# A change to a kernel

A Trainium2 kernel in raw Bass. Each change is traced through the code before it is run; then its result is given, and at the end why.

## The inputs

From the reference program:

~~~python
D_MODEL = 2048
BATCH = 1
SEQ = 256
DEPTH = 2
N_MIXERS = 2
GRID_W = 64
NORM_EPS = 1e-6
MLSTM_HEADS = 4
MLSTM_V_DIM = D_MODEL // MLSTM_HEADS
MLSTM_QK_DIM = MLSTM_V_DIM // 2
MLSTM_CHUNK = 128
MLSTM_F_BIAS_LO = 3.0
MLSTM_F_BIAS_HI = 6.0
MLSTM_IN = 2 * MLSTM_HEADS * MLSTM_QK_DIM + 2 * MLSTM_HEADS * MLSTM_V_DIM + 4 * MLSTM_HEADS
ATTN_HEAD_DIM = 128
ATTN_Q_HEADS = D_MODEL // ATTN_HEAD_DIM
ATTN_KV_HEADS = 4
ATTN_GROUPS = ATTN_Q_HEADS // ATTN_KV_HEADS
ATTN_Q_BLOCK = 128
ROPE_THETA = 10000.0
ATTN_IN = (ATTN_Q_HEADS + 2 * ATTN_KV_HEADS) * ATTN_HEAD_DIM
PEER_HEADS = 8
PEER_N_KEYS = 128
PEER_EXPERTS = PEER_N_KEYS ** 2
PEER_TOPK = 16
PEER_QUERY_DIM = 256
PEER_HALF = PEER_QUERY_DIM // 2
PEER_TOKEN_BLOCK = 128
PEER_V_SCALE = PEER_HEADS ** -0.5
kernel_name = "hybrid_mlstm_axialgqa_peer_encoder"
_drawn_inputs = setup_inputs
def setup_inputs(seed: int = 0) -> dict:
    key = jax.random.key(seed)
    ks = jax.random.split(key, 17)
    n_a = (DEPTH + N_MIXERS - 1) // N_MIXERS
    n_b = DEPTH // N_MIXERS
    f32 = jnp.float32
    nrm = lambda k, shape, scale: jax.random.normal(k, shape, f32) * scale
    gain = lambda k, shape: 1.0 + 0.05 * jax.random.normal(k, shape, f32)
    nq = ATTN_Q_HEADS * ATTN_HEAD_DIM
    f_bias = jnp.linspace(MLSTM_F_BIAS_LO, MLSTM_F_BIAS_HI, MLSTM_HEADS, dtype=f32)
    base = jnp.array([0.0, 1.0, 0.0, 1.0], f32)[:, None] * f_bias[None, :]
    return {
        'x': nrm(ks[0], (BATCH, SEQ, D_MODEL), 1.0),
        'ln_mix': gain(ks[1], (DEPTH, D_MODEL)),
        'ln_ffn': gain(ks[2], (DEPTH, D_MODEL)),
        'mlstm_w_in': nrm(ks[3], (n_a, D_MODEL, MLSTM_IN), D_MODEL ** -0.5),
        'mlstm_gate_bias': base[None] + nrm(ks[4], (n_a, 4, MLSTM_HEADS), 0.1),
        'mlstm_head_norm': gain(ks[5], (n_a, MLSTM_HEADS, MLSTM_V_DIM)),
        'mlstm_w_out': nrm(ks[6], (n_a, MLSTM_HEADS * MLSTM_V_DIM, D_MODEL), (MLSTM_HEADS * MLSTM_V_DIM) ** -0.5),
        'attn_w_in': nrm(ks[7], (n_b, D_MODEL, ATTN_IN), D_MODEL ** -0.5),
        'attn_q_norm': gain(ks[8], (n_b, ATTN_HEAD_DIM)),
        'attn_k_norm': gain(ks[9], (n_b, ATTN_HEAD_DIM)),
        'attn_w_out': nrm(ks[10], (n_b, nq, D_MODEL), nq ** -0.5),
        'peer_wq': nrm(ks[11], (DEPTH, D_MODEL, PEER_HEADS * PEER_QUERY_DIM), D_MODEL ** -0.5),
        'peer_k1': nrm(ks[12], (DEPTH, PEER_N_KEYS, PEER_HALF), PEER_HALF ** -0.5),
        'peer_k2': nrm(ks[13], (DEPTH, PEER_N_KEYS, PEER_HALF), PEER_HALF ** -0.5),
        'peer_u': nrm(ks[14], (DEPTH, PEER_EXPERTS, D_MODEL), D_MODEL ** -0.5),
        'peer_v': nrm(ks[15], (DEPTH, PEER_EXPERTS, D_MODEL), PEER_V_SCALE),
    }
def setup_inputs(seed=0):
    import zlib
    import numpy as np
    out = dict(_drawn_inputs(seed))
    spreads = {}
    factors = {'attn_q_norm': 4.857, 'attn_k_norm': 4.643}
    for name, (base, spread) in spreads.items():
        noise = np.random.default_rng([zlib.crc32(name.encode()), seed]).standard_normal(out[name].shape)
        drawn = base * np.exp(spread * noise) if base else spread * noise
        out[name] = __import__('jax').numpy.asarray(drawn.astype(out[name].dtype))
    for name, factor in factors.items():
        out[name] = (out[name] * factor).astype(out[name].dtype)
    return out
~~~

## The kernel

This version passes the check below. Parts that the changes do not touch are left out, as marked.

~~~python
import concourse.bass as bass
from concourse import mybir
from contextlib import ExitStack
import numpy as np
F32 = mybir.dt.float32
F32R = mybir.dt.float32r
U32 = mybir.dt.uint32
ALU = mybir.AluOpType
ACT = mybir.ActivationFunctionType
AX = mybir.AxisListType
P = 128
GRID_W = 64
# ... lines 13 to 17 left out
C_ID, C_IOTA, C_POW = 0, 128, 144
# ... lines 19 to 21 left out
M_TRI, M_ONES, M_MASK = 0, 256, 384
M_SEL = M_MASK + 4 * 256
# ... lines 24 to 56 left out
    def did(self, ins):
        self.n += 1
        ins.then_inc(self.sem, 1)
        return self.loop + self.n
    def need(self, count):
        self.eng.wait_ge(self.sem, count)
def trunk_kernel(nc, consts, x, ln_mix, ln_ffn, m_w_in, m_gate_bias, m_head_norm, m_w_out,
                 a_w_in, a_q_norm, a_k_norm, a_w_out, wq, k1T, k2T, uv_tab, out):
    D = x.shape[-1]
    KT = D // P
    NB = x.shape[1] // P
    T = NB * P
    M_HEADS, M_V = m_head_norm.shape[1:]
    M_QK = M_V // 2
    NQK, NV = M_HEADS * M_QK, M_HEADS * M_V
# ... lines 72 to 74 left out
    HEADS = wq.shape[1]
    TOPK = 16
    CH = 512
    QK = KT // 4
    SLOT = QK * CH
    NUV = NDIAG = 6
    RING = 2 * NUV
    UNITS = NB * HEADS
    assert SLOT == D and NB == 2 and T == 256 and M_V == CH and DH == P
    with ExitStack() as ctx:
        def sb(name, cols, dt=F32, rows=P):
# ... lines 86 to 90 left out
        def parts_in(name, cols, host, at=0):
# ... lines 92 to 95 left out
        shared = sb("shared", 3072)
        x_sb = sb("x_sb", NB * D)
        actT_sb = sb_placed("actT_sb", KT * T)
        ring_sb = sb_placed("ring_sb", RING * SLOT)
        arena = sb("arena", 3 * NB * D)
        gain = sb("gain", D)
# ... lines 102 to 106 left out
        ident = const[:, C_ID:C_ID + P]
# ... lines 108 to 111 left out
        ring = [ring_sb[:, s * SLOT:(s + 1) * SLOT] for s in range(RING)]
# ... lines 113 to 126 left out
        banks = [ctx.enter_context(nc.psum_tensor(f"bank{i}", [P, CH], F32)) for i in range(8)]
        acc, trb, mis = banks[0:4], banks[4:6], banks[6:8]
# ... lines 129 to 131 left out
        dve_done, act_done = sem("dve_done"), sem("act_done")
        ssq_ready, ms_ready, rstd_ready, xn_ready = sem("ssq_ready"), sem("ms_ready"), sem("rstd_ready"), sem("xn_ready")
        tr_full = [sem("tr_full_act"), sem("tr_full_dve")]
# ... lines 135 to 141 left out
        acc_out = sem("acc_out")
# ... lines 143 to 145 left out
        a_ready, bc_full, bc_used = sem("a_ready"), sem("bc_full"), sem("bc_used")
        negm_ready, en_ready, decay_ready = sem("negm_ready"), sem("en_ready"), sem("decay_ready")
        s_full, s_used, p_ready = sem("s_full"), sem("s_used"), sem("p_ready")
        h_full, h_out, msh_ready, rh_ready, h_ready = (sem(n) for n in ("h_full", "h_out", "msh_ready", "rh_ready", "h_ready"))
# ... lines 150 to 158 left out
        bank_done = sem("bank_done")
        tanh_in, tanh_out, w_ready, diag_ready = sem("tanh_in"), sem("tanh_out"), sem("w_ready"), sem("diag_ready")
        x_out, stored = sem("x_out"), sem("stored")
        mproj = arena[:, :].rearrange("p (b n) -> p b n", b=NB)
        m_v = mproj[:, :, 2 * NQK:2 * NQK + NV]
        m_o = mproj[:, :, 2 * NQK + NV:2 * NQK + 2 * NV]
        m_h = mproj[:, :, 0:NV]
# ... lines 166 to 178 stand in the diff
        a_sq = arena[:, 4096:5120]
        a_t1 = arena[:, 5120:6144].rearrange("p (b h d) -> p b h d", b=NB, d=DH)
        a_t2 = arena[:, 6144:7168].rearrange("p (b h d) -> p b h d", b=NB, d=DH)
        a_qT = arena[:, 7168:11264].rearrange("p (k t) -> p k t", t=T)
        a_gcos, a_gsin = ([[shared[:, m * 512 + (2 * i + b) * P:m * 512 + (2 * i + b + 1) * P] for b in range(NB)]
                           for i in range(2)] for m in range(2))
        a_kT = ring[10][:, 0:A_KV * T].rearrange("p (k t) -> p k t", t=T)
        a_P = [ring[11][:, i * 512:(i + 1) * 512].rearrange("p (b s) -> p b s", b=NB) for i in range(2)]
        a_PT = [ring[11][:, 1024 + i * 512:1024 + (i + 1) * 512].rearrange("p (s t) -> p s t", s=NB) for i in range(2)]
        a_mx, a_nmx, a_sum, a_rs = (sb(f"a_stat{i}", 4) for i in range(4))
        q_ssq, q_ms, q_r = sb("q_ssq", 8), sb("q_ms", 8), sb("q_r", 40)
        def q_scale(n, b, h=None):
            at = 8 * n + 4 * b
            return q_r[:, at:at + 4] if h is None else q_r[:, at + h:at + h + 1]
        scores = actT_sb[:, :]
# ... lines 194 to 196 left out
        def tile(cols, dt=F32):
            taken[0] += cols
            assert taken[0] <= 2560
            t = shared[:, taken[0] - cols:taken[0]]
            return t.bitcast(dt) if dt is not F32 else t
# ... lines 202 to 211 left out
        u_slot, v_slot = ring[0::2], ring[1::2]
# ... lines 213 to 220 left out
        GR = {}
# ... lines 222 to 232 left out
        def wait_bank(pe, g):
            if g >= 2:
                pe.wait_ge(tr_out[g % 2], g // 2)
        def wait_groups(eng, first, n):
            for par in range(2):
                last = max((g for g in range(first, first + n) if g % 2 == par), default=None)
                if last is not None:
                    eng.wait_ge(tr_out[par], last // 2 + 1)
        def copy_group(eng, copy, g, dst, cols=512, rows=P):
            eng.wait_ge(tr_full[g % 2], g // 2 + 1)
            src = trb[g % 2][0:rows, 0:cols]
            if len(dst.shape) == 3:
                src = src.rearrange("p (k t) -> p k t", t=dst.shape[2])
            copy(dst, src).then_inc(tr_out[g % 2], 1)
# ... lines 247 to 255 left out
        def hi_groups(act, copy, name, groups):
            for g in groups:
                at = GR[name] + g
                act.wait_ge(tr_full[at % 2], at // 2 + 1)
                copy(norm_dst(g, actT_hi), trb[at % 2][:, :].rearrange("p (k t) -> p k t", t=P)).then_inc(tr_hi, 1)
        def lo_groups(dve, name, groups):
            for g in groups:
                at = GR[name] + g
                dve.wait_ge(tr_hi, SPLIT[name] + g + 1)
                nc.vector.tensor_tensor(norm_dst(g, actT_lo), trb[at % 2][:, :].rearrange("p (k t) -> p k t", t=P),
                                        norm_dst(g, actT_hi).bitcast(F32), ALU.subtract).then_inc(tr_out[at % 2], 1)
        def hi_weights(act, c, quarters):
            for j in quarters:
                act.wait_ge(w_landed[j], c * 16 + 16)
                nc.scalar.copy(w_hi_of[j], ring[j]).then_inc(w_hi, 1)
        def lo_weights(eng, ops, c, quarters):
            for j in quarters:
                eng.wait_ge(w_hi, c * 4 + (j + 1))
                ops.tensor_tensor(w_lo_of[j], ring[j], w_hi_of[j].bitcast(F32), ALU.subtract).then_inc(w_lo[j], 1)
        def qkT_dst(g):
            return m_qkT[:, 2 * g:2 * g + 2, :]
# ... lines 277 to 287 left out
        def settle(eng):
            eng.sem_inc(waits_passed["pool" if eng is pool_engine[0] else "dve"], 1)
# ... lines 290 to 292 left out
        def _(sp):
            sp.dma_start(xb[0], x[0, 0:P, :]).then_inc(x_in[0], 16)
            sp.dma_start(const[:, :], consts[:, 0:C_KEPT]).then_inc(consts_in, 16)
            sp.dma_start(gain[:, :], ln_mix[0].partition_broadcast(P)).then_inc(gain_in, 16)
            sp.dma_start(xb[1], x[0, P:2 * P, :]).then_inc(x_in[1], 16)
            def load_chunks(w, first, n, column=0, skip=0):
                with sp.Fori(skip, n) as c:
                    for j in range(4):
                        sp.wait_ge(w_used, c * 4 + (4 * first + j + 1))
                        src = w[j * CH:(j + 1) * CH, bass.ds(c * CH + column * CH, CH)]
                        sp.dma_start(ring[j].rearrange("p (k n) -> p k n", n=CH),
                                     src.rearrange("(k p) n -> p k n", p=P)).then_inc(w_landed[j], 16)
            def load_queries(l):
# ... lines 306 to 310 left out
                rows = wq.rearrange("l h p n -> (l h p) n")
                def load(h, slots=wq_slot, landed=wq_landed):
                    for i in range(2):
                        sp.dma_start(slots[i].rearrange("p k n -> p (k n)"),
                                     rows[bass.ds(h * P + l * HEADS * P, P), i * SLOT:(i + 1) * SLOT]).then_inc(landed[i], 16)
# ... lines 316 to 328 left out
            sp.wait_ge(h_ready, 8)
# ... lines 330 to 345 left out
        def _(pool):
# ... lines 347 to 355 left out
            def gathers(l):
                quarters = 4 + 4 * (M_CHUNKS if l == 0 else ALL_CHUNKS)
                for u in range(UNITS):
                    gu, par = l * UNITS + u, u % 2
                    pool.wait_ge(idx_ready, gu + 1)
                    nc.gpsimd.tensor_copy(idx_cur[par][:, :], idx_next[:, :]).then_inc(idx_taken, 1)
                    pool.wait_ge(idx_taken, gu + 1)
                    for k in range(TOPK):
# ... lines 364 to 369 left out
                        at = slot_of(gu, k)
                        nc.gpsimd.indirect_dma_start(
                            out=uv_slot[at], out_offset=None, in_=uv_rows,
                            in_offset=bass.IndirectOffsetOnAxis(ap=idx_cur[par][:, k:k + 1], axis=0),
                        ).then_inc(uv_landed[at], 16)
            def lo_chunks(first, end):
# ... lines 376 to 386 stand in the diff
            lo_weights(pool, nc.gpsimd, 16, [2, 3])
            for n in range(5):
                pool.wait_ge(msq_ready, n + 1)
                rsqrt_of(q_r[:, 8 * n:8 * n + 8], q_ms[:, :], 8).then_inc(rq_ready, 1)
            norm(3, [0])
            gathers(1)
        @block.scalar
        def _(act):
            st = Steps(act, act_done)
            copy = nc.scalar.copy
            act.sem_inc(acc_out, 4)
            gains = [ln_mix[0], m_head_norm[0].rearrange("h v -> (h v)"), ln_ffn[0], ln_mix[1], ln_ffn[1]]
            def load_gain(i):
                act.dma_start(gain[:, :], gains[i].partition_broadcast(P)).then_inc(gain_in, 16)
            def square(s, b):
# ... lines 402 to 405 left out
                nc.scalar.activation(xn[b], xb[b], ACT.Square, accum_out=ssq[:, b:b + 1]).then_inc(ssq_ready, 1)
            def square_part(l, c, b):
                n = 8 * l + 2 * c + b
                act.wait_ge(acc_out, 4 + 2 * (M_CHUNKS if l == 0 else ALL_CHUNKS) - 8 + 2 * c + b + 1)
                if n:
                    act.wait_ge(ssq4_ready, n)
                nc.scalar.activation(sq_junk, xb[b][:, c * CH:(c + 1) * CH], ACT.Square,
                                     accum_out=ssq4[:, 4 * b + c:4 * b + c + 1]).then_inc(ssq4_ready, 1)
            def output_chunks(l, first):
                for c in range(3):
                    for b in range(NB):
                        square_part(l, c, b)
                    hi_weights(act, first + c + 1, [3])
                    if c < 2:
                        hi_weights(act, first + c + 2, [0])
                        copy_y(act, copy, l, c, 1)
                        hi_weights(act, first + c + 2, [1, 2])
# ... lines 423 to 431 stand in the diff
                    else:
                        act.wait_ge(w_used, c * 4 + 8)
                    nc.scalar.activation(dst[:, b, bass.ds(pair * (2 * CH) + par * CH, CH)],
                                         acc[2 * par + b][:, :], func).then_inc(acc_out, 1)
            def project(dst, c0, c1, func=ACT.Copy):
                with act.Fori(c0 // 2, c1 // 2) as pair:
                    for par in range(2):
                        project_chunk(dst, pair, par, func)
            for b in range(NB):
                square(0, b)
            act.dma_start(shared[:, 0:M_ALL], consts[:, C_KEPT:C_ALL]).then_inc(shared_in, 16)
            hi_weights(act, 0, [0])
            hi_groups(act, copy, "n0", range(0, 4))
            hi_weights(act, 0, [1])
            hi_groups(act, copy, "n0", range(4, 8))
            hi_weights(act, 0, [2])
            act.wait_ge(xn_ready, 2)
            load_gain(1)
            project_chunk(mproj, 0, 0)
            act.wait_ge(wg_in, 32)
            copy(w_gate_hi[:, :], w_gate[:, :]).then_inc(wg_hi, 1)
            project_chunk(mproj, 0, 1)
# ... lines 454 to 464 stand in the diff
            for i in range(16):
# ... lines 466 to 485 stand in the diff
            output_chunks(0, 12)
            def peer(l):
                def router_query(h, blocks=slice(0, NB)):
                    n = h + (l * (HEADS + 1) + 1) if blocks != slice(0, 1) else l * (HEADS + 1)
                    lo, hi = blocks.start, blocks.stop
                    act.wait_ge(rq_full, n + 1)
                    q_t = [t.rearrange("p (s t) -> p s t", s=2)[:, :, lo * P:hi * P] for t in (q_T[:, :], mis[0][:, :])]
                    nc.scalar.copy(*q_t).then_inc(rq_out, 1)
                def router_scores(h, blocks=slice(0, NB)):
# ... lines 495 to 498 left out
                    for b in range(lo, hi):
                        dst = scur[:, :] if (h, hi) == (0, 1) else scores_bh[:, b, h * (2 * P):(h + 1) * (2 * P)]
                        last = nc.scalar.activation(dst, mis[1][:, b * 2 * P:(b + 1) * 2 * P], ACT.Copy,
                                                    scale=rstd[:, b:b + 1])
                    last.then_inc(sc_out, 1)
                def gate_exp(gu):
                    act.wait_ge(top_ready, gu + 1)
                    nc.scalar.activation(g_exp[:, :], c_top[:, :], ACT.Exp, bias=negmax[:, :],
                                         accum_out=g_sum[:, :]).then_inc(gexp_ready, 1)
                def unit(u):
                    gu = l * UNITS + u
                    head = scored_head(u)
                    for k in range(TOPK):
# ... lines 512 to 517 left out
                        nc.scalar.activation(diag[slot_of(gu, k)][:, :], ident, ACT.Copy,
                                             scale=e_w[:, k:k + 1]).then_inc(diag_ready, 1)
                        if head is not None and k == QUERY_COPY_AT:
                            router_query(head)
                        if head is not None and k == SCORES_COPY_AT:
                            router_scores(head)
                def results(b):
                    for n in range(4):
# ... lines 526 to 529 left out
                        nc.scalar.copy(xb[b][:, n * CH:(n + 1) * CH], acc[n][:, :]).then_inc(x_out, 1)
# ... lines 531 to 562 left out
            def square_heads(c, n):
                if n:
                    act.wait_ge(msq_ready, n)
                for b in range(NB):
# ... lines 567 to 570 left out
                    nc.scalar.activation(a_sq[:, b * CH:(b + 1) * CH], acc[2 * (c % 2) + b][:, :],
                                         ACT.Square).then_inc(sq_ready, 1)
# ... lines 573 to 585 left out
            for b in range(NB):
                nc.scalar.copy(a_v[:, b, :], acc[2 + b][:, :]).then_inc(acc_out, 1)
# ... lines 588 to 590 left out
            for c in range(3):
# ... lines 592 to 594 left out
                hi_weights(act, 20 + c, [2])
                square_heads(19 + c, 2 + c)
            for h in range(A_HEADS + 2):
                if h < A_HEADS:
                    act.wait_ge(amax_ready, h + 1)
                    if h >= 2:
                        act.wait_ge(tr_full[apt(h - 2) % 2], apt(h - 2) // 2 + 1)
                    for b in range(NB):
                        nc.scalar.activation(a_P[h % 2][:, b, :], mis[h % 2][:, b * T:(b + 1) * T], ACT.Exp,
                                             bias=a_nmx[:, 2 * (h % 2) + b:2 * (h % 2) + b + 1],
                                             scale=q_scale(1 + h // 4, b, h % 4),
                                             accum_out=a_sum[:, 2 * (h % 2) + b:2 * (h % 2) + b + 1]).then_inc(ap_ready, 1)
                if 1 <= h <= A_HEADS and apt(h - 1) % 2 == 0:
                    if h >= 3:
                        act.wait_ge(o_full, h - 2)
                    copy_group(act, copy, apt(h - 1), a_PT[(h - 1) % 2])
                if h >= 2:
                    act.wait_ge(o_full, h - 1)
                    nc.scalar.copy(actT_hi[:, h - 2, :], acc[(h - 2) % 4][:, 0:T]).then_inc(o_hi, 1)
                if h == 4:
                    copy_queries(3)
                    hi_weights(act, 22, [3])
            hi_weights(act, 23, range(3))
# ... lines 618 to 620 left out
        def _(pe):
            mm, tp = nc.tensor.matmul, nc.tensor.transpose
# ... lines 623 to 625 left out
            def norm(s, name, b):
                pe.wait_ge(xn_ready, 2 * s + b + 1)
                transposes(name, xn[b], b)
            def transposed_group(name, src, g):
                at, q = GR[name] + g, g % 4
                wait_bank(pe, at)
                for i in range(4):
# ... lines 633 to 645 stand in the diff
                    if b == 0:
                        pe.wait_ge(w_lo[j], c + 1)
                    for k in range(QK):
                        x_hi, x_lo = (t[:, QK * j + k, b * P:(b + 1) * P] for t in (actT_hi, actT_lo))
                        w_hi_k, w_lo_k = (t[j][:, k * CH:(k + 1) * CH] for t in (w_hi_of, w_lo_of))
                        for i, (xp, wp) in enumerate(((x_hi, w_hi_k), (x_hi, w_lo_k), (x_lo, w_hi_k))):
                            last = mm(acc[2 * par + b][:, :], xp, wp, start=(j == 0 and k == 0 and i == 0),
                                      stop=(j == 3 and k == QK - 1 and i == 2), skip_group_check=True)
                    if b == 1:
                        last.then_inc(w_used, 1)
                    elif j == 3:
                        last.then_inc(first_full, 1)
                def by_quarters(c, par):
                    for j in range(4):
                        for b in range(NB):
                            quarter(c, par, b, j)
                        if after is not None:
                            after(c, j)
                def by_blocks(c):
                    for b, j in ((0, 0), (0, 1), (0, 2), (0, 3), (1, 0), (1, 1), (1, 2), (1, 3)):
                        quarter(c, c % 2, b, j)
                        within(b, j)
                if second is not None:
                    for b, j in ((0, 0), (0, 1), (1, 0), (1, 1), (0, 2), (1, 2), (0, 3), (1, 3)):
# ... lines 670 to 675 stand in the diff
                if after is not None:
                    for c in range(first, stop):
                        by_quarters(c, c % 2)
                elif first < stop:
                    with pe.Fori(first // 2, stop // 2) as pair:
                        for par in range(2):
                            by_quarters(pair * 2 + par, par)
                if within is not None:
                    by_quarters(end - 2, 0)
                    by_blocks(end - 1)
            ROUTER_PARTS = [(side, half) for side in range(2) for half in range(2)]
            def router(l, h, parts):
                for side, half in parts:
                    if side == 0:
                        pe.wait_ge(wq_landed[half], h * 16 + l * (HEADS - 1) * 16)
                    for k in range(8 * half, 8 * half + 8):
                        last = mm(mis[0][:, side * T:(side + 1) * T], wq_slot[half][:, k % 8, side * P:(side + 1) * P],
# ... lines 693 to 695 left out
            def first_router(l, b, chunks):
# ... lines 697 to 699 left out
                for side in range(2):
                    for k in range(4 * chunks[0], 4 * chunks[-1] + 4):
                        last = mm(mis[0][:, side * T + b * P:side * T + (b + 1) * P],
# ... lines 703 to 706 left out
            def y_transposes(l, c, b):
# ... lines 708 to 710 left out
                for i in range(4):
                    f = 4 * c + i
                    last = tp(trb[at % 2][:, i * P:(i + 1) * P], xn[b][:, f * P:(f + 1) * P], ident)
                last.then_inc(tr_full[at % 2], 1)
# ... lines 715 to 723 left out
            def y_behind(l, first):
                def after(c, j):
                    if c > first and j == 1:
                        for b in range(NB):
                            y_transposes(l, c - first - 1, b)
                return after
            def last_chunk(l):
                def within(b, j):
                    if (b, j) == (0, 1):
                        y_transposes(l, 2, 0)
                    elif (b, j) == (0, 2):
                        first_router(l, 0, (0, 1))
                    elif (b, j) == (0, 3):
                        first_router(l, 0, (2,))
                        y_transposes(l, 3, 0)
                        first_router(l, 0, (3,))
                        pe.wait_ge(keys_in, 32 * (l + 1))
                        router_scores(l, 0, (0,))
                    elif (b, j) == (1, 0):
                        y_transposes(l, 2, 1)
                return within
            norm(0, "n0", 0)
            project(0, 2, second=lambda: norm(0, "n0", 1))
            pe.wait_ge(wg_lo, 1)
            for k in range(KT):
                parts = ((w_gate_hi, actT_hi), (w_gate_lo, actT_hi), (w_gate_hi, actT_lo))
                for i, (wp, xp) in enumerate(parts):
                    last = mm(mis[0][0:16, 0:T], wp[:, k * 16:(k + 1) * 16], xp[:, k, :],
# ... lines 752 to 754 left out
            for b in range(NB):
                last = tp(mis[1][:, b * 16:(b + 1) * 16], gatesT[:, b * P:(b + 1) * P], const[0:16, C_ID:C_ID + 16])
            last.then_inc(gates_full, 1)
            project(2, 4)
            pe.wait_ge(shared_in, 16)
            pe.wait_ge(ls_ready, 1)
            for b in range(NB):
                for d in range(2):
                    o = mis[1][:, b * 8 + d * 4:b * 8 + d * 4 + 4]
                    both = b == (1 if d == 0 else 0)
                    last = mm(o, tri[d], gls[:, b * 8 + d * 4:b * 8 + d * 4 + 4], start=True, stop=not both)
# ... lines 766 to 791 stand in the diff
                if i >= 2:
                    pe.wait_ge(s_used, 2 * (i - 1))
                elif i == 0:
                    pe.wait_ge(bc_used, 16)
                for d in range(M_QK // P):
# ... lines 797 to 826 stand in the diff
                        mm(acc[n][:, :], ident, xb[b][:, n * CH:(n + 1) * CH], start=True, stop=False,
                           skip_group_check=True)
                def unit(u):
                    gu, end = l * UNITS + u, u % HEADS == HEADS - 1
                    for k in range(TOPK):
                        if k in queries_at(u):
                            head, part = queries_at(u)[k]
                            router(l, head, parts=[ROUTER_PARTS[part]])
                        if scored_head(u) is not None and k == SCORES_AT:
# ... lines 836 to 839 left out
                        for n in range(4):
                            last = mm(acc[n][:, :], diag[slot_of(gu, k)][:, :], v_slot[at][:, n * CH:(n + 1) * CH],
                                      start=False, stop=end and k == TOPK - 1, skip_group_check=True)
                            if end and k == TOPK - 1 and n < 3:
# ... lines 844 to 862 left out
            def transposed_heads(at, src):
                wait_bank(pe, at)
                for i in range(4):
                    head, b = i // 2, i % 2
                    last = tp(trb[at % 2][:, i * P:(i + 1) * P], src[:, b, head * P:(head + 1) * P], ident)
                last.then_inc(tr_full[at % 2], 1)
# ... lines 869 to 880 left out
            wait_groups(pe, GR["akT"], 8)
# ... lines 882 to 890 left out
            pe.wait_ge(acc_out, 4 + 2 * 21)
            for h in range(A_HEADS + 1):
                if h + 2 < A_HEADS:
                    a_scores(h + 2)
                if h == 4:
                    transposed_queries(3)
                    wait_groups(pe, GR["aqT_last"], 2)
                if h < A_HEADS:
# ... lines 899 to 904 left out
                    last.then_inc(tr_full[g % 2], 1)
                if h >= 1:
# ... lines 907 to 910 left out
                    elif o >= 2:
                        pe.wait_ge(acc_out, 4 + 2 * 21 + o - 1)
# ... lines 913 to 921 left out
        def _(dve):
            v = nc.vector
            st = Steps(dve, dve_done)
            did, need = st.did, st.need
            copy = v.tensor_copy
# ... lines 927 to 997 left out
            def add_output(first, l, split=None):
                stage, gain_no = 2 * l + 1, 2 * l + 2
                def add_part(c, b):
                    if b == 0:
                        dve.wait_ge(first_full, first + c + 1)
                    else:
                        dve.wait_ge(w_used, 4 + 4 * (first + c) + 4)
                    cols = slice(c * CH, (c + 1) * CH)
                    v.tensor_tensor(xb[b][:, cols], acc[2 * (c % 2) + b][:, :], xb[b][:, cols], ALU.add).then_inc(acc_out, 1)
                    dve.wait_ge(acc_out, 4 + 2 * (first + c) + b + 1)
                    v.tensor_tensor(xn[b][:, cols], xb[b][:, cols], gain[:, cols], ALU.mult).then_inc(y_ready, 1)
# ... lines 1009 to 1045 left out
            copy(gatesT[:, :], mis[0][0:16, 0:T]).then_inc(gT_ready, 1)
# ... lines 1047 to 1072 left out
            v.tensor_tensor(w4(ga), g_i, w4(mis[1]), ALU.subtract).then_inc(a_ready, 1)
            for g in range(8):
                if (GR["qk"] + g) % 2:
                    copy_group(dve, copy, GR["qk"] + g, qkT_dst(g))
            dve.wait_ge(shared_in, 16)
            for i in range(8):
                dve.wait_ge(bc_full, i + 1)
                for b in range(NB):
                    mask = shared[:, M_MASK + (2 * (i // 4) + b) * 256:M_MASK + (2 * (i // 4) + b + 1) * 256]
                    v.tensor_tensor_reduce(m_D(2 * i + b), mis[i % 2][:, 0:T], mask, 1.0, 0.0, ALU.add,
                                           ALU.max, m_M[:, 2 * i + b:2 * i + b + 1]).then_inc(bc_used, 1)
            dve.wait_ge(bc_used, 16)
            did(v.tensor_scalar(m_negM[:, :], m_M[:, :], -1.0, None, ALU.mult))
            need(st.n)
# ... lines 1087 to 1089 left out
            for i in range(8):
                head, b = i // 2, i % 2
                dve.wait_ge(s_full, i + 1)
                for d in range(2):
                    k = (d * M_HEADS + head) * 2 + b
                    dve.wait_ge(decay_ready, k + 1)
                    v.tensor_tensor_reduce(m_D(k), mis[i % 2][:, 0:T], m_D(k), M_QK ** -0.5, 0.0,
# ... lines 1097 to 1103 left out
            for i in range(8):
                did(v.tensor_scalar(m_D(i), m_D(i), m_rr[:, i:i + 1], None, ALU.mult))
            for i in range(8):
                need(st.n - 7 + i)
                v.scalar_tensor_tensor(out=m_D(i), in0=m_D(8 + i), scalar=m_rr[:, 8 + i:9 + i],
                                       in1=m_D(i), op0=ALU.mult, op1=ALU.add).then_inc(p_ready, 1)
            for h in range(M_HEADS):
# ... lines 1111 to 1138 stand in the diff
                    gu, b, more = l * UNITS + u, u // HEADS, u < UNITS - 1
                    need(st.n)
                    if gu:
                        dve.wait_ge(w_ready, gu * TOPK)
                    need(did(v.tensor_scalar(gate_cur[:, :], gate_next[:, :], 0.5, None, ALU.mult)))
                    def expert(k):
                        at, c = slot_of(gu, k), slice(k, k + 1)
# ... lines 1146 to 1160 left out
                    for k in range(TOPK):
# ... lines 1162 to 1164 left out
                        if more and k == values_at:
                            head = min(u + 1, HEADS - 1)
                            pairs = side_top(l, u + 1, l * (HEADS + 1) + head + 2)
# ... lines 1168 to 1201 left out
            def rotate_products(c, n, b, i):
# ... lines 1203 to 1210 left out
                v.tensor_tensor(t2[:, :, :, 1], x2[:, :, :, 0],
                                s2[:, :, 1].unsqueeze(1).to_broadcast([P, HC, 64]), ALU.mult).then_inc(acc_out, 1)
                return st.n
            def rotate_sums(c, at, dst, is_key):
                for b in range(NB):
                    need(at[b])
                    dve.wait_ge(acc_out, 4 + 2 * c + b + 1)
# ... lines 1218 to 1336 left out
~~~

## The check

Each version is built for the chip and then run in the instruction-level simulator with its race detector on. The run must end, and the outputs must be finite and agree with the reference within bounds. A version can fail by a data race, a semaphore race, a deadlock, NaN or inf, wrong values, a read of memory that it has not written, or a refusal by the build. The simulator fills memory that was never written with NaN and refuses most reads of bytes that still belong to an earlier tile.

## Change 1, to the kernel above

~~~diff
--- before.py
+++ after.py
@@ -166,13 +166,17 @@
         m_qkT = ring_sb[:, 10 * SLOT:12 * SLOT].rearrange("p (k t) -> p k t", t=T)
         def m_D(u):
             return mproj[:, u // 8, (u % 8) * T:(u % 8 + 1) * T]
-        m_PT = actT_sb[:, 0:M_HEADS * 2 * T].rearrange("p (h s t) -> p h s t", h=M_HEADS, s=NB)
+        m_PT = ring[11].rearrange("p (h s t) -> p h s t", h=M_HEADS, s=NB)
         g_sb, gf, ge, gd, gr, gz, gz2, gp = (sb(f"gate{i}", 32) for i in range(8))
         gls, ga, gB = sb("gls", 16), sb("ga", 16), sb("gB", 16)
         aT = sb("aT", T, rows=8)
         m_M, m_negM, m_nm, m_en, m_den, m_dn, m_rr = (sb(f"m_stat{i}", 16) for i in range(7))
         h_ssq, h_ms, h_r = sb("h_ssq", 8), sb("h_ms", 8), sb("h_r", 8)
         h_junk = ring[10][:, 0:CH]
+        h_bank = [acc[0], acc[1], mis[0], mis[1]]
+        H_ORDER = [(b, h) for b in range(NB) for h in range(M_HEADS - 1)] + [(b, M_HEADS - 1) for b in range(NB)]
+        def h_count(g):
+            return H_ORDER.index((g // 4, g % 4)) + 1
         a_k = arena[:, 0:1024].rearrange("p (b n) -> p b n", b=NB)
         a_v = arena[:, 1024:2048].rearrange("p (b n) -> p b n", b=NB)
         a_q = [arena[:, 2048 + i * 1024:3072 + i * 1024].rearrange("p (b n) -> p b n", b=NB) for i in range(2)]
@@ -376,11 +380,11 @@
                 with pool.Fori(first, end) as c:
                     lo_weights(pool, nc.gpsimd, c, range(4))
             norm(0)
-            lo_chunks(1, 13)
+            lo_chunks(1, 12)
             for b in range(NB):
                 pool.wait_ge(msh_ready, b + 1)
                 rsqrt_of(h_r[:, 4 * b:4 * b + 4], h_ms[:, 4 * b:4 * b + 4], 4).then_inc(rh_ready, 1)
-            lo_chunks(13, 16)
+            lo_chunks(12, 16)
             norm(1, [0])
             gathers(0)
             norm(2)
@@ -423,9 +427,9 @@
             def split_ahead(c, quarters=3):
                 hi_weights(act, c, [3])
                 hi_weights(act, c + 1, range(quarters))
-            def project_chunk(dst, pair, par, func=ACT.Copy):
+            def project_chunk(dst, pair, par, func=ACT.Copy, split=split_ahead):
                 c = pair * 2 + par
-                split_ahead(c)
+                split(c)
                 for b in range(NB):
                     if b == 0:
                         act.wait_ge(first_full, c + 1)
@@ -454,11 +458,18 @@
             act.wait_ge(exp_in, 1)
             nc.scalar.activation(ge[:, 0:16], gf[:, 0:16], ACT.Exp, scale=-1.0).then_inc(exp_out, 1)
             project(mproj, 2, 4)
-            for g in range(8):
-                if (GR["qk"] + g) % 2 == 0:
-                    copy_group(act, copy, GR["qk"] + g, qkT_dst(g))
-            project(mproj, 4, 6)
-            copy_group(act, copy, GR["a"], aT[:, :], cols=T, rows=8)
+            def split_among_copies(c):
+                hi_weights(act, c, [3])
+                for q in range(3):
+                    if c == 4:
+                        copy_group(act, copy, GR["qk"] + 2 * q, qkT_dst(2 * q))
+                    hi_weights(act, c + 1, [q])
+                    if c == 5 and q == 0:
+                        copy_group(act, copy, GR["a"], aT[:, :], cols=T, rows=8)
+            assert GR["qk"] % 2 == 0 and GR["a"] % 2 == 0
+            project_chunk(mproj, 2, 0, split=split_among_copies)
+            copy_group(act, copy, GR["qk"] + 6, qkT_dst(6))
+            project_chunk(mproj, 2, 1, split=split_among_copies)
             project_chunk(mproj, 3, 0)
             act.wait_ge(negm_ready, 1)
             nc.scalar.activation(m_en[:, :], m_nm[:, :], ACT.Exp).then_inc(en_ready, 1)
@@ -466,20 +477,24 @@
                 nc.scalar.activation(m_D(i), m_D(i), ACT.Exp,
                                      bias=m_negM[:, i:i + 1]).then_inc(decay_ready, 1)
             project_chunk(mproj, 3, 1)
-            project(mproj, 8, 12, ACT.Sigmoid)
+            project(mproj, 8, 10, ACT.Sigmoid)
+            project_chunk(mproj, 5, 0, ACT.Sigmoid)
             for h in range(M_HEADS):
                 if (GR["pt"] + h) % 2 == 0:
                     copy_group(act, copy, GR["pt"] + h, m_PT[:, h, :, :])
             for i in range(8):
                 act.wait_ge(h_full, i + 1)
                 b, head = i // 4, i % 4
-                nc.scalar.copy(m_h[:, b, head * M_V:(head + 1) * M_V], acc[i % 4][:, :]).then_inc(h_out, 1)
+                nc.scalar.copy(m_h[:, b, head * M_V:(head + 1) * M_V], h_bank[i % 4][:, :]).then_inc(h_out, 1)
                 if i:
                     st.need(st.n)
-                st.did(nc.scalar.activation(h_junk, acc[i % 4][:, :], ACT.Square, accum_out=h_ssq[:, i:i + 1]))
+                st.did(nc.scalar.activation(h_junk, h_bank[i % 4][:, :], ACT.Square, accum_out=h_ssq[:, i:i + 1]))
                 if i == 3:
-                    hi_weights(act, 12, [3])
-            hi_groups(act, copy, "h", range(8))
+                    hi_weights(act, 11, [3])
+            project_chunk(mproj, 5, 1, ACT.Sigmoid, split=lambda c: hi_weights(act, c + 1, range(3)))
+            hi_groups(act, copy, "h", range(4))
+            hi_weights(act, 12, [3])
+            hi_groups(act, copy, "h", range(4, 8))
             act.wait_ge(h_ready, 8)
             load_gain(2)
             hi_weights(act, 13, range(3))
@@ -633,13 +648,11 @@
                     f = 4 * q + i
                     last = tp(trb[at % 2][:, i * P:(i + 1) * P], src[:, f * P:(f + 1) * P], ident)
                 last.then_inc(tr_full[at % 2], 1)
-            def transposes(name, src, b, ready=None):
+            def transposes(name, src, b):
                 for g in range(4 * b, 4 * b + 4):
-                    if ready is not None:
-                        pe.wait_ge(ready, g + 1)
                     transposed_group(name, src, g)
                 wait_groups(pe, GR[name] + 4 * b, 4)
-            def project(first, end, second=None, within=None, after=None):
+            def project(first, end, second=None, within=None, after=None, opening=None):
                 def quarter(c, par, b, j):
                     if j == 0:
                         pe.wait_ge(acc_out, c * 2 + (b + 1))
@@ -670,6 +683,10 @@
                         if (b, j) == (1, 0):
                             second()
                         quarter(first, 0, b, j)
+                    by_quarters(first + 1, 1)
+                    first += 2
+                if opening is not None:
+                    opening(lambda b, j: quarter(first, 0, b, j))
                     by_quarters(first + 1, 1)
                     first += 2
                 stop = end - 2 if within is not None else end
@@ -766,26 +783,35 @@
                     if both:
                         last = mm(o, ones, gls[:, (1 - b) * 8 + d * 4:(1 - b) * 8 + d * 4 + 4], start=False, stop=True)
             last.then_inc(cum_full, 1)
-            pe.wait_ge(acc_out, 4 + 8)
-            for g in range(8):
-                wait_bank(pe, GR["qk"] + g)
-                for i in range(4):
-                    tile, b = 2 * g + i // 2, i % 2
-                    last = tp(trb[(GR["qk"] + g) % 2][:, i * P:(i + 1) * P], mproj[:, b, tile * P:(tile + 1) * P], ident)
-                last.then_inc(tr_full[(GR["qk"] + g) % 2], 1)
-            project(4, 6)
-            pe.wait_ge(a_ready, 1)
-            wait_bank(pe, GR["a"])
-            for b in range(NB):
-                last = tp(trb[GR["a"] % 2][0:8, b * P:(b + 1) * P], ga[:, b * 8:(b + 1) * 8], ident)
-            last.then_inc(tr_full[GR["a"] % 2], 1)
-            wait_groups(pe, GR["a"], 1)
-            for i in range(8):
-                if i >= 2:
-                    pe.wait_ge(bc_used, 2 * (i - 1))
-                mm(mis[i % 2][:, 0:T], shared[0:8, M_SEL + i * P:M_SEL + (i + 1) * P], aT[:, :],
-                   start=True, stop=True).then_inc(bc_full, 1)
-            project(6, 8)
+            def transposed_qk(groups):
+                pe.wait_ge(acc_out, 4 + 8)
+                for g in groups:
+                    wait_bank(pe, GR["qk"] + g)
+                    for i in range(4):
+                        tile, b = 2 * g + i // 2, i % 2
+                        last = tp(trb[(GR["qk"] + g) % 2][:, i * P:(i + 1) * P], mproj[:, b, tile * P:(tile + 1) * P], ident)
+                    last.then_inc(tr_full[(GR["qk"] + g) % 2], 1)
+            def transposed_a():
+                pe.wait_ge(a_ready, 1)
+                wait_bank(pe, GR["a"])
+                for b in range(NB):
+                    last = tp(trb[GR["a"] % 2][0:8, b * P:(b + 1) * P], ga[:, b * 8:(b + 1) * 8], ident)
+                last.then_inc(tr_full[GR["a"] % 2], 1)
+            def broadcast_a(first):
+                wait_groups(pe, GR["a"], 1)
+                for i in (first, first + 1):
+                    if i >= 2:
+                        pe.wait_ge(bc_used, 2 * (i - 1))
+                    mm(mis[i % 2][:, 0:T], shared[0:8, M_SEL + i * P:M_SEL + (i + 1) * P], aT[:, :],
+                       start=True, stop=True).then_inc(bc_full, 1)
+            def among_values(c, j):
+                if c == 4:
+                    transposed_qk((2 * j, 2 * j + 1))
+                elif (c, j) == (5, 0):
+                    transposed_a()
+                elif (c, j) in ((5, 2), (5, 3), (6, 0), (6, 1)):
+                    broadcast_a({(5, 2): 0, (5, 3): 2, (6, 0): 4, (6, 1): 6}[c, j])
+            project(4, 8, after=among_values)
             wait_groups(pe, GR["qk"], 8)
             for i in range(8):
                 head, b = i // 2, i % 2
@@ -797,30 +823,56 @@
                     last = mm(mis[i % 2][:, 0:T], m_qkT[:, 2 * head + d, b * P:(b + 1) * P],
                               m_qkT[:, NQK // P + 2 * head + d, :], start=(d == 0), stop=(d == M_QK // P - 1))
                 last.then_inc(s_full, 1)
-            project(8, 12)
-            for h in range(M_HEADS):
-                wait_bank(pe, GR["pt"] + h)
-                pe.wait_ge(p_ready, 2 * h + 2)
-                for i in range(4):
-                    s, b = i // 2, i % 2
-                    last = tp(trb[(GR["pt"] + h) % 2][:, i * P:(i + 1) * P], m_D(2 * h + b)[:, s * P:(s + 1) * P], ident)
-                last.then_inc(tr_full[(GR["pt"] + h) % 2], 1)
-            pe.wait_ge(acc_out, 4 + 24)
-            wait_groups(pe, GR["pt"], M_HEADS)
-            for i in range(8):
-                b, head = i // 4, i % 4
-                if i >= 4:
-                    pe.wait_ge(h_out, i - 3)
-                    pe.wait_ge(act_done, i - 3)
-                for s in range(NB):
-                    last = mm(acc[i % 4][:, :], m_PT[:, head, s, b * P:(b + 1) * P],
-                              m_v[:, s, head * M_V:(head + 1) * M_V], start=(s == 0), stop=(s == NB - 1))
-                last.then_inc(h_full, 1)
-            transposes("h", m_h[:, 0], 0, h_ready)
-            pe.wait_ge(h_out, 8)
-            pe.wait_ge(act_done, 8)
-            project(12, 16, second=lambda: transposes("h", m_h[:, 1], 1, h_ready), within=last_chunk(0),
-                    after=y_behind(0, 12))
+            def heads_between(c, j):
+                if (c, j) != (10, 3):
+                    return
+                for h in range(M_HEADS):
+                    wait_bank(pe, GR["pt"] + h)
+                    pe.wait_ge(p_ready, 2 * h + 2)
+                    for i in range(4):
+                        s, b = i // 2, i % 2
+                        last = tp(trb[(GR["pt"] + h) % 2][:, i * P:(i + 1) * P], m_D(2 * h + b)[:, s * P:(s + 1) * P], ident)
+                    last.then_inc(tr_full[(GR["pt"] + h) % 2], 1)
+                pe.wait_ge(acc_out, 4 + 22)
+                wait_groups(pe, GR["pt"], M_HEADS)
+                for i in range(8):
+                    b, head = i // 4, i % 4
+                    if i >= 4:
+                        pe.wait_ge(h_out, i - 3)
+                        pe.wait_ge(act_done, i - 3)
+                    for s in range(NB):
+                        last = mm(h_bank[i % 4][:, :], m_PT[:, head, s, b * P:(b + 1) * P],
+                                  m_v[:, s, head * M_V:(head + 1) * M_V], start=(s == 0), stop=(s == NB - 1))
+                    last.then_inc(h_full, 1)
+            project(8, 12, after=heads_between)
+            def gated(b, groups):
+                for g in groups:
+                    pe.wait_ge(h_ready, h_count(4 * b + g))
+                    transposed_group("h", m_h[:, b], 4 * b + g)
+            def output_opening(quarter):
+                gated(0, range(3))
+                pe.wait_ge(h_out, 8)
+                pe.wait_ge(act_done, 8)
+                wait_groups(pe, GR["h"], 1)
+                quarter(0, 0)
+                gated(0, [3])
+                wait_groups(pe, GR["h"] + 1, 1)
+                quarter(0, 1)
+                gated(1, range(2))
+                wait_groups(pe, GR["h"] + 2, 1)
+                quarter(0, 2)
+                gated(1, [2])
+                wait_groups(pe, GR["h"] + 4, 1)
+                quarter(1, 0)
+                gated(1, [3])
+                wait_groups(pe, GR["h"] + 5, 1)
+                quarter(1, 1)
+                wait_groups(pe, GR["h"] + 3, 1)
+                quarter(0, 3)
+                for j in (2, 3):
+                    wait_groups(pe, GR["h"] + 4 + j, 1)
+                    quarter(1, j)
+            project(12, 16, opening=output_opening, within=last_chunk(0), after=y_behind(0, 12))
             def peer(l):
                 def seed(b):
                     for n in range(4):
@@ -1111,28 +1163,39 @@
                 if (GR["pt"] + h) % 2:
                     copy_group(dve, copy, GR["pt"] + h, m_PT[:, h, :, :])
             dve.wait_ge(gain_in, 32)
-            dve.wait_ge(acc_out, 4 + 24)
+            FIRST_HEADS = (M_HEADS - 1) * M_V
+            dve.wait_ge(acc_out, 4 + 22)
             for b in range(NB):
-                did(v.tensor_tensor(m_o[:, b, :], m_o[:, b, :], gain[:, :], ALU.mult))
+                did(v.tensor_tensor(m_o[:, b, 0:FIRST_HEADS], m_o[:, b, 0:FIRST_HEADS], gain[:, 0:FIRST_HEADS], ALU.mult))
             gated = st.n
             def head_ms(b):
                 dve.wait_ge(act_done, 4 * b + 4)
                 c = slice(4 * b, 4 * b + 4)
                 v.tensor_scalar(h_ms[:, c], h_ssq[:, c], 1.0 / M_V, EPS, ALU.mult, ALU.add).then_inc(msh_ready, 1)
-            head_ms(0)
+            def gate_head(b, head):
+                at = m_h[:, b, head * M_V:(head + 1) * M_V]
+                i = 4 * b + head
+                v.scalar_tensor_tensor(out=at, in0=at, scalar=h_r[:, i:i + 1],
+                                       in1=m_o[:, b, head * M_V:(head + 1) * M_V],
+                                       op0=ALU.mult, op1=ALU.mult).then_inc(h_ready, 1)
+            for b in range(NB):
+                head_ms(b)
             for b in range(NB):
                 dve.wait_ge(h_out, 4 * b + 4)
                 dve.wait_ge(rh_ready, b + 1)
                 need(gated)
-                for head in range(M_HEADS):
-                    at = m_h[:, b, head * M_V:(head + 1) * M_V]
-                    i = 4 * b + head
-                    v.scalar_tensor_tensor(out=at, in0=at, scalar=h_r[:, i:i + 1],
-                                           in1=m_o[:, b, head * M_V:(head + 1) * M_V],
-                                           op0=ALU.mult, op1=ALU.mult).then_inc(h_ready, 1)
+                for head in range(M_HEADS - 1):
+                    gate_head(b, head)
+            dve.wait_ge(acc_out, 4 + 24)
+            for b in range(NB):
+                did(v.tensor_tensor(m_o[:, b, FIRST_HEADS:], m_o[:, b, FIRST_HEADS:], gain[:, FIRST_HEADS:], ALU.mult))
+            lo_groups(dve, "h", [0])
+            for b in range(NB):
+                need(st.n - 1 + b)
+                gate_head(b, M_HEADS - 1)
                 if b == 0:
-                    head_ms(1)
-                lo_groups(dve, "h", range(4 * b, 4 * b + 4))
+                    lo_groups(dve, "h", [1])
+            lo_groups(dve, "h", range(2, 8))
             add_output(12, 0)
             def peer(l):
                 def unit(u):
~~~

### Trace

1. Hunks in order.
   - `m_PT` moves from `actT_sb` to `ring[11]`. `h_bank`, `H_ORDER` and `h_count` are new.
   - Pool: `lo_chunks` splits at 12 instead of 13.
   - ACT: `project_chunk` takes a `split`. The qk and a copies are threaded through chunks 4 and 5. Chunk 11 is evacuated after the head loop, and heads read `h_bank`. `hi_groups("h")` is cut in two around `hi_weights(12,[3])`.
   - PE: `transposes` loses `ready`, and `project` gains `opening`. qk, a and broadcast work sits inside `project(4, 8)`, head work after quarter (10,3), and chunk 12 has a hand-ordered opening.
   - DVE: gating is split into heads 0-2 and head 3. Both `head_ms` calls come first, and the `lo_groups` calls are reordered.

2. `m_PT` size and lifetime. 4·2·256 = 2048 columns equals SLOT. `m_qkT` covers slots 10 and 11. Does a pt copy overwrite keys still being read? The copies wait on `tr_full` of transposes that PE issues after all eight score products, and TensorE matmuls complete in program order, as the Trainium skill's TensorE page states. The score reads are therefore over. `h_junk` is in `ring[10]`, which is disjoint. The placements of `xn`, `wq_slot`, `actT_lo` and `w_lo_of` are left out. The printed `sp.wait_ge(h_ready, 8)` follows every `m_PT` read. `xn` writes in `add_output` follow `first_full` 13, also later than those reads.

3. Why the move matters: chunk 11 now runs after the heads and still reads the normalised activations. With `m_PT` out of `actT_sb`, the pt copies leave them alone. Next writer is `hi_groups("h")`, after `project_chunk(mproj, 5, 1)`, whose b=1 part waits `w_used` 11·4+8 = 52, the end of chunk 11. `lo_groups` waits `acc_out` 28 and `tr_hi`. The activations survive.

4. qk among chunk 4. After j=0 PE transposes groups 0,1; j=1: 2,3; j=2: 4,5; j=3: 6,7. ACT does hi(4,3), copy 0, hi(5,0), copy 2, hi(5,1), copy 4, hi(5,2), chunk 4 out, copy 6. Can this cycle? hi(5,0) needs chunk 4 quarter 0 used, which PE finishes before transposing group 0. Group 2 waits for copy 0, which needs only group 0. Chunk 4 out needs quarter 3, for which hi(4,3) came first. Copy 6 needs group 6, whose bank was freed by copy 4. DVE's odd copies need `a_ready` work, fed by `cum_full`, issued earlier. No cycle.

5. Chunk 5. `transposed_a` after (5,0) needs `a_ready` and the bank freed by copy 6, which precedes ACT's chunk 5. ACT: hi(5,3), hi(6,0), copy a, hi(6,1), hi(6,2). hi(6,0) needs (5,0) used, and copy a needs the transpose right behind it. Broadcast pairs at (5,2),(5,3),(6,0),(6,1) cover i = 0..7, with `bc_used` waits 2,4,...,12 as in the old loop. DVE writes `m_D` over the q/k columns only after `bc_full`, behind all qk transposes. ACT's `negm_ready` wait comes after hi(7,0..2), and chunk 6 needs nothing later from ACT. This section drains.

6. Heads after (10,3). Chunk 10 uses acc[0], acc[1]; `acc_out` 26 = 4+22 means chunks 0..10 are evacuated. Banks are acc[0], acc[1], mis[0], mis[1]. Are the mis banks still read by DVE's score reduction? PE has waited `p_ready` 8. Those results come after `m_rr`, built from the reductions' outputs; the lines between are left out, but the dependence is by data. i=4..7 wait `h_out` and `act_done` 1..4, so both ACT reads of each bank are over. `m_h` overwrites `m_D` only after `h_full`, behind all pt transposes. Chunk 11 goes to acc[2], acc[3], with waits 23 and 24 (chunk 9 out). No head bank is shared with it.

7. Weights around the heads. ACT at chunk 10: hi(10,3), hi(11,0..2); at i=3, hi(11,3); then hi(12,0..2), chunk 11 out, groups 0-3, hi(12,3), groups 4-7. The count order is unbroken, which `w_hi` waits c·4+j+1 require. Pool finishes c=11 before `msh_ready`, so chunk 11 on PE does not depend on the rsqrt. With the old split at 13 Pool would have needed hi(12,3) first; the new bound 12 avoids that. hi(12,j) waits for landed data, which SP loads only after chunk 11's quarter j is used.

8. DVE gating. Chunk 11 is columns 1536:2048 of `m_o`, exactly head 3; FIRST_HEADS = 3·512. The first multiply waits 26 and the second 28. `need(st.n - 1 + b)` selects the b-th of two `did` operations, and `lo_groups` does not change `st.n`. `gain` is reloaded after `h_ready` 8, behind both. `h_count`: g=0,1,2 → 1,2,3; g=4,5,6 → 4,5,6; g=3 → 7; g=7 → 8. This matches DVE's issue order.

9. Opening of chunk 12. PE transposes 0,1,2; group 2's bank needs lo 0. DVE does lo 0 after `acc_out` 28, and ACT's hi 0 follows chunk 11. Group 3 needs `h_ready` 7 and lo 1: DVE runs gate(0,3), then lo 1, neither waiting for group 3. Group 4 needs lo 2, group 5 lo 3, group 6 lo 4, group 7 lo 5. hi 4 follows hi(12,3), which needs only chunk 11's last quarter. gate(1,3) needs nothing from PE here. There is no ring of waits.

10. Quarter order: (0,0),(0,1),(0,2),(1,0),(1,1),(0,3),(1,2),(1,3). Groups waited for: h+0, 1, 2, 4, 5, 3, 6, 7, each matching its (b,j). `w_used` increments on b=1 go j=0..3, and each j's `w_lo` wait on b=0 precedes its b=1 use. `first_full` rises at (0,3), the last b=0 quarter. Before (0,0) PE waits `h_out` 8 and `act_done` 8, covering acc[0], acc[1] and the later router use of mis. The lambda reads `first` before it is increased; then 13, an empty range at 14, 14 and 15 follow as before.

11. Flags and operands. Interleaved transposes and broadcasts use trb and mis banks while acc groups are open; `first_mm` clears bits per bank, so partial sums hold. GpSimd gains no PSUM operand. ACT and DVE do not read one head bank together, since DVE reads `h_ssq` and ACT's copy `m_h`, not the bank. The new asserts ask for even GR values; the table is left out, but the former parity test on qk copies and ACT's `a` copy fit them.

12. Weighing: no fault is found in the printed lines. The riskiest new access is the pt copy into `ring[11]`, over the keys, closed by `tr_full` behind the score products, with some risk left in unseen aliases of slot 11. Next is `h_bank` on mis, closed by `p_ready` 8. The forecast is that the version passes.

Verdict before the run: it passes the check (chance of passing: 84 in 100).

### Result

The version passed the check. It also gave the right result on a Trainium2 chip.

## Why change 1 passed

A near version read memory that it had not written, or went out of bounds:

~~~text
RuntimeError: Attempt to read data for sbuf tensor actT_hi_50 (id: 19) accessed memory that's potentially conflicting with
  - actT_sb (line 86, 
~~~

From that version to this one:

~~~diff
--- before.py
+++ after.py
@@ -167,5 +167,5 @@
         def m_D(u):
             return mproj[:, u // 8, (u % 8) * T:(u % 8 + 1) * T]
-        m_PT = actT_sb[:, 0:M_HEADS * 2 * T].rearrange("p (h s t) -> p h s t", h=M_HEADS, s=NB)
+        m_PT = ring[11].rearrange("p (h s t) -> p h s t", h=M_HEADS, s=NB)
         g_sb, gf, ge, gd, gr, gz, gz2, gp = (sb(f"gate{i}", 32) for i in range(8))
         gls, ga, gB = sb("gls", 16), sb("ga", 16), sb("gB", 16)
~~~

The easiest place to break was the layer input held in `actT_hi`. Before the change, `project(8, 12)` came before the `pt` transposes on PE, so `m_PT` could reuse `actT_sb[:, 0:M_HEADS * 2 * T]`, 2048 of its 4096 columns. Now `heads_between` runs after quarter (10, 3). Chunk 11 follows the head products and still reads `actT_hi` in every quarter.

The line that keeps this right is `m_PT = ring[11].rearrange(...)`. It is the only difference from the near version. There, the ACT and DVE copies into `m_PT` put P transposed over half of `actT_sb`. The message says that a read through `actT_hi_50` meets bytes potentially conflicting with `actT_sb`. The reader is likely a chunk 11 matmul; the printed part does not name the instruction.

Slot 11 is free by then. It held half of `m_qkT`, last read by the score products. The copies wait on `tr_full` of transposes issued behind those products, and the Trainium skill's TensorE page says that matmuls complete in program order. `h_junk` stays in `ring[10]`. The next refill of `actT_hi`, by `hi_groups(act, copy, "h", range(4))`, follows the evacuation of chunk 11, whose second block waits `w_used` 11·4 + 8 = 52.

The trace in hindsight. The forecast was right. Step 3 decided it: chunk 11 now reads the activations after the heads, and moving `m_PT` leaves them intact. The near version's run bears this out: with that one line put back, a read through `actT_hi` is refused. The last step ranked the copy into `ring[11]` as the riskiest access, while the shown failure concerns the bytes that the move left alone; step 3 had covered them.

The recount agrees: `acc_out` 26 and 28, `bc_used` 2 to 12, `h_count` 1 to 8.

Step 2 left open what else lies in slot 11, step 6 rested on unprinted lines about `m_rr`, and step 11 on the unseen `GR` table. The pass settles these doubts for the checked run: no conflict was reported, and both conditions of the new assert held.

To carry over. When a block is moved ahead of the last chunk of a projection, list each scratch view that the block writes and check that none shares bytes with the operands which the remaining chunk still reads.
